# A change to a kernel

A Trainium2 kernel in raw Bass. Each change is traced through the code before it is run; then its result is given, and at the end why.

## The inputs

From the reference program:

~~~python
D_MODEL = 1024
BATCH = 1
SEQ = 512
DEPTH = 2
DEC_BATCH = 8
DEC_SEQ = 4
PAST_LEN = 4096
PAGE_SIZE = 128
D_MIX = 2 * D_MODEL
D_CONV = D_MIX // 2
D_SSD = D_MIX - D_CONV
SSD_HEAD_DIM = 64
SSD_HEADS = D_SSD // SSD_HEAD_DIM
SSD_GROUPS = 2
SSD_HEADS_PER_GROUP = SSD_HEADS // SSD_GROUPS
SSD_STATE = 128
SSD_CONV = 4
SSD_CHUNK = 128
SHORT_CONV = 3
D_XBC = D_SSD + 2 * SSD_GROUPS * SSD_STATE
D_IN_PROJ = 3 * D_CONV + D_SSD + D_XBC + SSD_HEADS
D_FF = 2816
N_EXPERTS = 8
TOP_K = 2
D_FF_EXPERT = D_FF // TOP_K
N_DENSE = (DEPTH + 1) // 2
N_MOE = DEPTH // 2
EPS = 1e-6
kernel_name = 'hymba_style_shortconv_ssd_hybrid_step'
~~~

The reference program's inputs, by name, type and shape:

~~~text
x_prompt: float32 [1, 512, 1024]
x_sample: float32 [8, 4, 1024]
c_prompt: float32 [1, 1024]
c_sample: float32 [8, 1024]
state_conva: float32 [2, 8, 2, 1024]
state_convb: float32 [2, 8, 3, 1536]
state_ssm: float32 [2, 8, 16, 64, 128]
ada_w: float32 [2, 1024, 6144]
ada_b: float32 [2, 6144]
norm_pre_mix: float32 [2, 1024]
norm_post_mix: float32 [2, 1024]
norm_pre_ffn: float32 [2, 1024]
norm_post_ffn: float32 [2, 1024]
w_in: float32 [2, 1024, 5648]
w_out: float32 [2, 2048, 1024]
conva_w: float32 [2, 3, 1024]
convb_w: float32 [2, 4, 1536]
convb_b: float32 [2, 1536]
dt_bias: float32 [2, 16]
a_log: float32 [2, 16]
d_skip: float32 [2, 16]
ssd_norm: float32 [2, 1024]
ffd_w_gate: float32 [1, 1024, 2816]
ffd_w_up: float32 [1, 1024, 2816]
ffd_w_down: float32 [1, 2816, 1024]
moe_router: float32 [1, 1024, 8]
moe_w_gate: float32 [1, 8, 1024, 1408]
moe_w_up: float32 [1, 8, 1024, 1408]
moe_w_down: float32 [1, 8, 1408, 1024]
~~~

## The kernel

This version passes the check below. Parts that the changes do not touch are left out, as marked.

~~~python
from contextlib import ExitStack
import numpy as np
import concourse.bass as bass
from concourse import mybir
ALU = mybir.AluOpType
ACT = mybir.ActivationFunctionType
F32 = mybir.dt.float32
F32R = mybir.dt.float32r
AX_X = mybir.AxisListType.X
P = 128
D = 1024
KT = D // P
# ... lines 13 to 15 left out
T = SEQ + NS
HALF = T // 2
DEPTH = 2
HEADS, HD, NST = 16, 64, 128
# ... lines 20 to 22 left out
CH = 128
NCH = SEQ // CH
XBC = 12
FT = 11
NE = 8
NEXP = (2, NE)
CAP = 256
CAPT = CAP // P
MAXU = (2 * T + NE * (CAP - 1)) // CAP
SLAB = KT * P
SLABMAX = FT * P
# ... lines 34 to 37 left out
MOD_AT = {(0, "pre_mix"): (4, 5), (0, "cum"): (6,), (0, "gate"): (7,), (0, "post_mix"): (8, 9), (0, "pre_ffn"): (10, 11),
# ... lines 39 to 48 left out
CONST, NCONST = columns(("tri", P), ("ident", P), ("ones", 1), ("tri_seq", NS), ("same_seq", NS), ("in_seq", NB),
                        ("eps", 1), ("before", NE * NE))
N_XBC, N_MIX, N_GU, N_DOWN = XBC, 4 * KT, 2 * FT, KT
EP = (N_GU + N_DOWN) // 2
LAYER_PAIRS = (N_XBC + N_MIX + 2 * KT) // 2 + NEXP[0] * EP
class Tally:
    def __init__(self, sem, engine):
        self.sem, self.engine, self.base, self.n = sem, engine, 0, 0
    def step(self, ins):
        ins.then_inc(self.sem, 1)
        self.n += 1
    def settle(self):
        self.engine.wait_ge(self.sem, self.base + self.n)
    def enter(self, i, each):
        outer = (self.base, self.n, each)
        self.base, self.n = self.base + self.n + i * each, 0
        return outer
    def leave(self, outer, times):
        base, n, each = outer
        assert self.n == each, (self.n, each)
        self.base, self.n = base, n + times * each
def hybrid_decoder(nc, xT, cT, pack, const, count, w_router, s_conva, s_convb, s_ssm, w_ada, w_xbc, w_mix, w_out, w_gu0, w_dn0, w_gu1,
                   w_dn1, yT, o_ap, o_bp, o_sp, o_as, o_bs, o_ss):
    x_spill = nc.dram_tensor("x_spill", [P, KT * T], F32).ap()
    w_gu, w_dn = (w_gu0, w_gu1), (w_dn0, w_dn1)
    with ExitStack() as ctx:
        def sb(name, shape, dt=F32, where=ctx):
            return where.enter_context(nc.sbuf_tensor(name, shape, dt))
        def sem(name):
            return ctx.enter_context(nc.semaphore(name))
# ... lines 79 to 91 stand in the diff
        h_hi = sb("h_hi", [P, KT, T], F32R)
        h_lo = sb("h_lo", [P, KT, T], F32R)
        xreg = sb("xreg", [P, KT * T])
        wreg = sb("wreg", [P, 6480])
        with ExitStack() as mixer:
# ... lines 97 to 100 left out
        with ExitStack() as experts:
            hid_hi = sb("hid_hi", [P, FT, T], F32R, experts)
            hid_lo = sb("hid_lo", [P, FT, T], F32R, experts)
            f = sb("f", [P, KT, T], F32, experts)
        with ExitStack() as routed:
            htok_hi = sb("htok_hi", [P, NCH + 1, D], F32R, routed)
            htok_lo = sb("htok_lo", [P, NCH + 1, D], F32R, routed)
            G = sb("G", [P, NCH + 1, CAP], F32R, routed)
            Gt = sb("Gt", [P, CAPT, T], F32R, routed)
            hidu_hi = sb("hidu_hi", [P, FT, CAP], F32R, routed)
            hidu_lo = sb("hidu_lo", [P, FT, CAP], F32R, routed)
            place = sb("place", [P, NCH + 1, NE], F32, routed)
            before_c = sb("before_c", [P, NCH + 2, NE], F32, routed)
            n_units = sb("n_units", [P, NE], F32, routed)
            end_unit = sb("end_unit", [P, NE], F32, routed)
            is_expert = sb("is_expert", [P, MAXU + 1, NE], F32, routed)
            of_unit = sb("of_unit", [P, MAXU + 1], F32, routed)
            first_of = sb("first_of", [P, MAXU + 1], F32, routed)
            own8 = sb("own8", [P, NCH + 1, NE], F32, routed)
            own_place = sb("own_place", [P, NCH + 1], F32, routed)
# ... lines 121 to 127 stand in the diff
            return cst[:, a:b]
        def prm(layer, name):
            a, b = PACK[name]
            return par[:, layer, a:b]
        def view(buf, at, *shape):
            v = buf[:, at:at + int(np.prod(shape))]
            if len(shape) == 2:
                v = v.rearrange("p (a b) -> p a b", a=shape[0])
            if len(shape) == 3:
                v = v.rearrange("p (a b c) -> p a b c", a=shape[0], b=shape[1])
            return v
# ... lines 139 to 142 left out
        def over(v, n):
            return v.unsqueeze(len(v.shape)).broadcast_to([*v.shape, n])
        ident, tri, ones = con("ident"), con("tri"), con("ones").to_broadcast([P, P])
# ... lines 146 to 151 left out
        S = view(xreg, 2048, GROUPS, GH * HD)
# ... lines 153 to 156 left out
        x_st = [raw[:, j // 2, SLAB + CH * (j % 2):SLAB + CH * (j % 2 + 1)] for j in range(GT)]
        B_st = raw[:, 0, SLAB + 2 * CH:SLAB + 3 * CH]
        dA_st = raw[:, 1, SLAB + 2 * CH:SLAB + 2 * CH + GH]
# ... lines 160 to 163 left out
        S0 = view(wreg, 0, GROUPS, GH * HD)
        xe_s = view(wreg, 1024, D)
        Bt_s = view(wreg, 2048, 2 * NST)
        Bm = view(wreg, 2304, 2 * NST)
        ecum_s = view(wreg, 2560, HEADS, NS)
        yo_s = view(wreg, 3072, KT, NS)
        yd_s = view(wreg, 3328, KT, NS)
        ub = view(wreg, 3584, 3 + T)
        acc = view(wreg, 4131, T)
        gc_s = view(wreg, 4675, T)
        ya_f = view(wreg, 5219, T)
        dt_t = view(wreg, 5763, 5, HEADS)
        dA = view(wreg, 5843, 5, HEADS)
        cum = view(wreg, 5923, 5, HEADS)
        wend = view(wreg, 6003, 5, HEADS)
        dec = view(wreg, 6083, NCH, HEADS)
        dec_s = view(wreg, 6147, NB, HEADS)
        dA_s = view(wreg, 6275, NB, HEADS)
        nap = view(wreg, 6403, KT, 2)
        nbp = view(wreg, 6419, XBC, 3)
        expA = view(wreg, 6455, HEADS)
        sp_x = view(wreg, 4131, 5, HEADS)
        sp_e = view(wreg, 4211, 5, HEADS)
        sp_t = view(wreg, 4291, 5, HEADS)
        sp_l = view(wreg, 4371, 5, HEADS)
        sp_r = view(wreg, 4451, 5, HEADS)
        yb_t = (acc, ub[:, 0:T])
        rg = (gc_s, ya_f)
        sq = view(wreg, 0, KT, T)
        rstd = view(wreg, KT * T, T)
        ta = view(wreg, KT * T + T, T)
        tb = view(wreg, KT * T + 2 * T, T)
        smp = view(wreg, KT * T + 3 * T, KT, NS)
        f_routed = sq
# ... lines 198 to 203 stand in the diff
        pm = view(wreg, 1064, 5)
        rank = view(wreg, 1072, 5, NE)
        cmp = view(wreg, 1152, NE, NE)
        cmq = view(wreg, 1216, NE, NE)
# ... lines 208 to 213 stand in the diff
        taken = [sem("taken0"), sem("taken1")]
        ada_landed = [sem("ada_landed0"), sem("ada_landed1")]
        ada_used = sem("ada_used")
# ... lines 217 to 237 left out
        hidhi_ready, hid_ready = sem("hidhi_ready"), sem("hid_ready")
        logits_done, router_x, router_e, comb_ready = (sem("logits_done"), sem("router_x"), sem("router_e"),
                                                       sem("comb_ready"))
# ... lines 241 to 247 stand in the diff
        yehi_ready, ye_ready, scattered = sem("yehi_ready"), sem("ye_ready"), sem("scattered")
        f_added, units_over = sem("f_added"), sem("units_over")
        FIRST, USES = [], []
        pair = 0
        for L in range(DEPTH):
            FIRST.append({"xbc": pair, "mix": pair + N_XBC // 2, "outA": pair + (N_XBC + N_MIX) // 2,
                          "outB": pair + (N_XBC + N_MIX + KT) // 2, "exp": pair + (N_XBC + N_MIX) // 2 + KT})
# ... lines 255 to 260 left out
        def mod_bank(place, n):
            return {"cum": 6, "gate": 4, "post_ffn": 4 + n % 2}.get(place, 6 + n % 2)
        def sums(idx):
# ... lines 264 to 269 stand in the diff
            sp.dma_start(cst[:, :], const).then_inc(params_in, 16)
            sp.dma_start(par[:, :, :].rearrange("p l n -> p (l n)"), pack).then_inc(params_in, 16)
            sp.dma_start(router[:, :], w_router).then_inc(params_in, 16)
            sp.dma_start(xreg[:, :], xT).then_inc(x_in, 16)
            def load_pair(m, src, cols):
                for s in range(2):
                    sp.wait_ge(lo_split, m * 2 + s + 1)
                    sp.dma_start(raw[:, s, 0:cols], src(s)).then_inc(raw_landed[s], 16)
            for L in range(DEPTH):
                first = FIRST[L]
                with sp.Fori(0, N_XBC // 2) as i:
                    load_pair(i + first["xbc"], lambda s: w_xbc[L, i * 2 + s], SLAB)
                with sp.Fori(0, N_MIX // 2) as i:
                    load_pair(i + first["mix"], lambda s: w_mix[L, i * 2 + s], SLAB)
                with sp.Fori(0, KT) as i:
                    load_pair(i + first["outA"], lambda s: w_out[L, i * 2 + s], SLAB)
                def expert(u, e):
                    with sp.Fori(0, FT) as j:
                        load_pair(u * EP + j + first["exp"], lambda s: w_gu[L][e, j * 2 + s], SLAB)
                    with sp.Fori(0, N_DOWN // 2) as j:
                        load_pair(u * EP + j + (FT + first["exp"]), lambda s: w_dn[L][e, j * 2 + s], SLABMAX)
                if L == 0:
                    with sp.Fori(0, NEXP[0]) as e:
                        expert(e, e)
                else:
# ... lines 295 to 301 stand in the diff
        @block.gpsimd
        def _(pool):
            def ada_load(n):
                for q in range(4):
                    pool.wait_ge(ada_used, n * 4 + (q + 1))
                    pool.dma_start(adaw[:, q % 2, :], w_ada[n, q]).then_inc(ada_landed[q % 2], 16)
# ... lines 308 to 312 left out
            for L in range(DEPTH):
# ... lines 314 to 327 left out
                with pool.Fori(0, KT) as i:
                    pool.wait_ge(chunk_pe, i + (KT * L + 1))
                    for j in range(GT):
                        nc.gpsimd.tensor_copy(x_st[j], mix[:, (i % 2) * GT + j, bass.ds((i // 2) * CH, CH)])
                    nc.gpsimd.tensor_copy(B_st, mix[:, i % 2 + B0, bass.ds((i // 2) * CH, CH)])
                    nc.gpsimd.tensor_copy(dA_st, dA[:, i // 2, bass.ds((i % 2) * GH, GH)]).then_inc(staged, 1)
                    pool.wait_ge(chunk_act, i * 2 + (1 + 2 * KT * L))
                    nc.gpsimd.tensor_tensor(Ce, Ce, mix[:, i % 2 + C0, bass.ds((i // 2) * CH, CH)].unsqueeze(
                        1).broadcast_to([P, GH, CH]), ALU.mult).then_inc(chunk_Ce, 1)
# ... lines 337 to 342 left out
                ada_loads(L, "gate")
# ... lines 344 to 355 left out
                pool.dma_start(z.rearrange("p k t -> p (k t)"), x_spill if L else xT).then_inc(x_back, 16)
                ada_loads(L, "post_mix")
                ada_loads(L, "pre_ffn")
# ... lines 359 to 365 stand in the diff
                ada_loads(L, "post_ffn")
# ... lines 367 to 378 stand in the diff
                st.settle()
                nc.scalar.activation(to, to, ACT.Exp, scale=-0.5).then_inc(rstd_ready, 1)
            def modulate(L, nth, shift):
                act.wait_ge(smp_ready, 2 * L + nth + 1)
                nc.scalar.copy(h_hi[:, :, SEQ:T], smp).then_inc(hhi_ready, 1)
                base = (2 * L + nth) * KT
                outer = None
                with act.Fori(0, KT) as k:
                    outer = st.enter(k, 1)
# ... lines 388 to 390 left out
                    st.settle()
                    nc.scalar.copy(h_hi[:, k, 0:SEQ], sq[:, k, 0:SEQ]).then_inc(hhi_ready, 1)
                st.leave(outer, KT)
            act.wait_ge(params_in, 64)
            nc.scalar.activation(cond[:, :, :], cond[:, :, :], ACT.Silu).then_inc(cond_ready, 1)
            for s in range(2):
                hi(0, s, SLAB)
            act.wait_ge(x_in, 16)
            for L in range(DEPTH):
                first = FIRST[L]
# ... lines 401 to 406 left out
                act.wait_ge(dt_x, 2 * L + 1)
                st.step(nc.scalar.activation(expA, prm(L, "a_log"), ACT.Exp))
                st.settle()
# ... lines 410 to 415 stand in the diff
                        used(i + first["xbc"], s)
                        act.wait_ge(conv_done, t + (1 + (XBC + KT) * L))
                        nc.scalar.copy(halves(ub[:, 3:3 + T]), bank(s)).then_inc(taken[s], 1)
                        hi(i + (first["xbc"] + 1), s, SLAB)
                        act.wait_ge(conv_done, t + (2 + (XBC + KT) * L))
                        nc.scalar.activation(mix[:, t, :], acc, ACT.Silu).then_inc(xbc_ready, 1)
# ... lines 422 to 430 left out
                with act.Fori(0, KT) as i:
                    mA, mB = i * 2 + first["mix"], i * 2 + (first["mix"] + 1)
                    used(mA, 0)
                    nc.scalar.copy(halves(gc_s), bank(0)).then_inc(taken[0], 1)
                    hi(mB, 0, SLAB)
# ... lines 436 to 439 left out
                    used(mA, 1)
                    hi(mB, 1, SLAB)
                    act.wait_ge(taken[0], mB + 2)
                    nc.scalar.copy(ya_hi[:, i, :], ya_f).then_inc(yahi_ready, 1)
                    hi(mB + 1, 0, SLAB)
                    used(mB, 1)
# ... lines 446 to 451 stand in the diff
                    act.wait_ge(gy_ready, k + (KT * L + 1))
                    nc.scalar.activation(mix[:, k + XBC, :], mix[:, k, :], ACT.Square).then_inc(sq_ready, 1)
                for g in range(GROUPS):
                    make_rstd(NORMS * L + GATE + g, D // GROUPS, rg[g])
                act.wait_ge(state_out, 16 * (L + 1))
                with act.Fori(0, KT // 2) as i:
                    for s in range(2):
                        used(i + first["outA"], s)
                        nc.scalar.copy(halves(x[:, i * 2 + s, :]), bank(s)).then_inc(taken[s], 1)
                        hi(i + (first["outA"] + 1), s, SLAB)
                        act.wait_ge(ybf_ready, i * 2 + (s + 1 + KT * L))
                        nc.scalar.copy(h_hi[:, i * 2 + s, :], yb_t[s]).then_inc(ybhi_ready, 1)
# ... lines 464 to 467 left out
                def second_half(i, ahead):
                    for s in range(2):
                        used(i + first["outB"], s)
                        if ahead:
                            hi(i + (first["outB"] + 1), s, SLAB)
                        act.wait_ge(taken[s], i + (first["outB"] + 2))
# ... lines 474 to 480 left out
                    nc.scalar.activation(sq[:, k, :], x[:, k, :], ACT.Square).then_inc(sq_ready, 1)
                make_rstd(NORMS * L + PRE_FFN, D, rstd)
                modulate(L, 1, 3 * KT)
# ... lines 484 to 501 stand in the diff
                        with act.Fori(0, N_DOWN // 2 - 1) as j:
                            for s in range(2):
                                used(m0 + FT + j, s)
                                hi(m0 + FT + 1 + j, s, SLABMAX)
                        for s in range(2):
                            used(m0 + (EP - 1), s)
                            hi(m0 + EP, s, SLAB)
                else:
                    for c in range(NCH + 1):
                        rows = CH if c < NCH else NS
                        for part, to in enumerate((htok_hi, htok_lo)):
                            act.wait_ge(tok_turned, 2 * c + part + 1)
                            nc.scalar.copy(to[0:rows, c, :].rearrange("p (a b) -> p a b", a=2),
                                           ps[0:rows, 2 * part:2 * part + 2, :]).then_inc(tok_taken, 1)
                    act.wait_ge(table_ready, 1)
                    n = act.value_load(units[0:1, 0:1], min_val=1, max_val=MAXU)
                    def ye_upper(u, k, s):
                        act.wait_ge(y_turned, u * KT + (k + 1))
                        nc.scalar.activation(ye_hi[:, s, :].rearrange("p (c f) -> p c f", c=CAPT)[:, 0, :],
                                             ps[:, 2 * s + 1, 0:P], ACT.Copy, scale=cj[:, 0:1])
# ... lines 522 to 528 stand in the diff
                            nc.scalar.copy(hu_hi[:, 2 * q:2 * q + 2, :],
# ... lines 530 to 556 stand in the diff
                for k in range(KT):
                    if L == 0:
                        act.wait_ge(taken[k % 2], first["exp"] + EP * NEXP[0] - (N_DOWN // 2) + k // 2 + 2)
                        nc.scalar.activation(sq[:, k, :], f[:, k, :], ACT.Square).then_inc(sq_ready, 1)
                    else:
                        nc.scalar.activation(f[:, k, :], f_routed[:, k, :], ACT.Square).then_inc(sq_ready, 1)
                make_rstd(NORMS * L + POST_FFN, D, rstd)
        @block.vector
# ... lines 565 to 573 stand in the diff
            def link(ins):
                st.step(ins)
                st.settle()
            def coefficients(L, gain, which, one):
# ... lines 578 to 585 left out
            def times_rstd_samples(src):
                link(v.tensor_tensor(smp, src[:, :, SEQ:T], rstd[:, SEQ:T].unsqueeze(1).broadcast_to([P, KT, NS]),
                                     ALU.mult))
                link(v.tensor_tensor(by_seq(smp), by_seq(smp), over(coef[:, :, 1:NM], TS), ALU.mult))
            def modulate(L, nth, idx, gain, shift, scale):
# ... lines 591 to 601 left out
                link(v.tensor_tensor(h_lo[:, :, SEQ:T], smp, h_hi[:, :, SEQ:T].bitcast(F32), ALU.subtract))
                with dve.Fori(0, KT) as k:
                    dve.wait_ge(hhi_ready, k + (base * (KT + 1) + 2))
                    v.tensor_tensor(h_lo[:, k, 0:SEQ], sq[:, k, 0:SEQ], h_hi[:, k, 0:SEQ].bitcast(F32), ALU.subtract
                                    ).then_inc(h_ready, 1)
            def residual(L, idx, gain, gate, src, old, scaled):
                coefficients(L, gain, gate, False)
                dve.wait_ge(rstd_ready, NORMS * L + idx + 1)
                times_rstd_samples(src)
                link(v.tensor_tensor(x[:, :, SEQ:T], smp, old[:, :, SEQ:T], ALU.add))
                with dve.Fori(0, KT) as k:
                    outer = st.enter(k, 1)
                    link(v.tensor_tensor(scaled[:, k, 0:SEQ], src[:, k, 0:SEQ], rstd[:, 0:SEQ], ALU.mult))
                    v.scalar_tensor_tensor(x[:, k, 0:SEQ], scaled[:, k, 0:SEQ], coef[:, k, 0:1], old[:, k, 0:SEQ],
                                           ALU.mult, ALU.add).then_inc(x_ready, 1)
                st.leave(outer, KT)
            def convolve(weights, taps, i, windows, tails, bias, before):
# ... lines 619 to 623 left out
                st.settle()
                for j in range(taps):
                    w = weights[:, bass.ds(i + j * n, 1)]
# ... lines 627 to 630 left out
                    else:
                        st.settle()
# ... lines 633 to 638 left out
            dve.sem_inc(lo_split, PRIME)
# ... lines 640 to 647 left out
            def ada_take(L, n, g, b):
                dve.wait_ge(ada_used, n * 4 + (4 + PRIME))
# ... lines 650 to 654 left out
                v.tensor_tensor(mod[:, L, bass.ds(g * 4, 4), :], modT[:, :, 0:NM],
                                over(prm(L, "ada_b")[:, bass.ds(g * 4, 4)], NM), ALU.add).then_inc(ada_out, 1)
# ... lines 657 to 660 left out
            with dve.Fori(0, 4) as n:
                outer = st.enter(n, 4)
                ada_take(0, n, n, 6)
            st.leave(outer, 4)
            for L in range(DEPTH):
                first = FIRST[L]
# ... lines 667 to 694 left out
                v.tensor_tensor(dA_s[0:NS], dA[0:NS, NCH:NCH + 1, :].broadcast_to([NS, NB, HEADS]),
                                over(con("in_seq")[0:NS], HEADS), ALU.mult).then_inc(dA_ready, 1)
                dve.wait_ge(windows_in, 32 * (L + 1))
                with dve.Fori(0, N_XBC // 2) as i:
                    outer = st.enter(i, 2 * 9)
                    for s in range(2):
                        t = i * 2 + s
                        dve.wait_ge(taken[s], i + (first["xbc"] + 2))
# ... lines 703 to 739 left out
                with dve.Fori(0, KT) as i:
                    outer = st.enter(i, 7 + 7 + 2 + 2 + 3)
# ... lines 742 to 759 left out
                    v.tensor_tensor(E, E, cbm.unsqueeze(1).broadcast_to([P, GH, CH]), ALU.mult).then_inc(chunk_G, 1)
# ... lines 761 to 815 left out
                for s in range(2):
                    dve.wait_ge(taken[s], first["outB"] + 1)
                def second_half(i, ahead):
                    for s in range(2):
# ... lines 820 to 822 left out
                        if ahead:
                            lo(i + (first["outB"] + 1), s, SLAB)
# ... lines 825 to 832 left out
                if L:
# ... lines 834 to 839 left out
                    v.tensor_tensor(pr, pr, over(pm, NE), ALU.subtract).then_inc(router_x, 1)
# ... lines 841 to 843 left out
                    link(v.tensor_tensor(pr, pr, over(pm, NE), ALU.mult))
                    before = con("before").rearrange("p (e j) -> p e j", e=NE)
                    with dve.Fori(0, NCH + 1) as c:
                        outer = st.enter(c, 5)
                        other = pr[:, bass.ds(c, 1), :].broadcast_to([P, NE, NE])
                        own = pr[:, c, :].unsqueeze(2).broadcast_to([P, NE, NE])
# ... lines 850 to 854 left out
                    st.leave(outer, NCH + 1)
# ... lines 856 to 859 left out
                    link(v.tensor_tensor(comb[:, :, :], comb[:, :, :], over(pm, NE), ALU.mult))
                    v.tensor_scalar(rank, rank, 1.0, None, ALU.mult).then_inc(chosen, 1)
                    dve.wait_ge(chosen, 1)
                    dve.wait_ge(iota_in, 16)
# ... lines 864 to 868 left out
                    for c in range(NCH + 1):
                        link(v.tensor_tensor(before_c[:, c + 1, :], before_c[:, c, :],
                                             ps[:, 7, 128 + NE * c:128 + NE * (c + 1)], ALU.add))
                    total = before_c[:, NCH + 1, :]
                    link(v.tensor_scalar(n_units[:, :], total, 0.0, None, ALU.is_gt))
                    for c in range(1, -(-T // CAP)):
                        link(v.tensor_scalar(end_unit[:, :], total, float(c * CAP), None, ALU.is_gt))
                        link(v.tensor_tensor(n_units[:, :], n_units[:, :], end_unit[:, :], ALU.add))
                    link(v.tensor_tensor(cmp, before, n_units[:, :].unsqueeze(1).broadcast_to([P, NE, NE]), ALU.mult))
                    link(v.tensor_reduce(end_unit[:, :], cmp, axis=AX_X, op=ALU.add))
                    link(v.tensor_scalar(own8[:, 0, :], end_unit[:, :], float(CAP), None, ALU.mult))
                    link(v.tensor_tensor(before_c[:, 0:NCH + 1, :], before_c[:, 0:NCH + 1, :],
                                         own8[:, 0:1, :].broadcast_to([P, NCH + 1, NE]), ALU.add))
# ... lines 882 to 885 left out
                    link(v.tensor_tensor(is_expert[:, :, :], end_unit[:, :].unsqueeze(1).broadcast_to([P, MAXU + 1, NE]),
                                         over(iota[:, 0:MAXU + 1], NE), ALU.is_gt))
                    link(v.tensor_reduce(of_unit[:, :], is_expert[:, :, :], axis=AX_X, op=ALU.add))
                    link(v.tensor_scalar(of_unit[:, :], of_unit[:, :], -1.0, float(NE), ALU.mult, ALU.add))
                    link(v.tensor_tensor(is_expert[:, :, :], over(of_unit[:, :], NE),
                                         iota[:, 0:NE].unsqueeze(1).broadcast_to([P, MAXU + 1, NE]), ALU.is_equal))
                    link(v.tensor_scalar(first_of[:, :], iota[:, 0:MAXU + 1], -float(CAP), None, ALU.mult))
                    st.step(v.tensor_copy(units[:, 0:1], end_unit[:, NE - 1:NE]))
                    v.tensor_copy(units[:, 1:MAXU + 2], of_unit[:, :]).then_inc(table_ready, 1)
# ... lines 895 to 911 stand in the diff
                        m0, tiles = e * EP + first["exp"], e * FT
                        with dve.Fori(0, FT - 1) as j:
                            gate_up(m0, tiles, j, SLAB, halves(ta), halves(tb), bank(1), hid_hi, hid_lo)
                        gate_up(m0, tiles, FT - 1, SLABMAX, halves(ta), halves(tb), bank(1), hid_hi, hid_lo)
                        def down(j, cols):
                            for s in range(2):
                                dve.wait_ge(hid_ready, tiles + (FT + 1))
                                used(m0 + FT + j, s)
                                f_k = halves(f[:, j * 2 + s, :])
                                v.tensor_tensor(f_k, f_k, bank(s), ALU.add).then_inc(taken[s], 1)
                                lo(m0 + FT + 1 + j, s, cols)
                            ada_take(1, e * (N_DOWN // 2) + j + NG // 2, e * (N_DOWN // 2) + j, 6)
                        with dve.Fori(0, N_DOWN // 2 - 1) as j:
                            outer = st.enter(j, 4)
                            down(j, SLABMAX)
                        st.leave(outer, N_DOWN // 2 - 1)
                        down(N_DOWN // 2 - 1, SLAB)
                    st.leave(outer2, NEXP[0])
                    residual(L, POST_FFN, "post_ffn", 5, f[:, :, :], x, sq)
                else:
                    ut = Tally(unit_steps, dve)
                    def make_places(u):
                        for src, to in ((comb, own_comb), (place, own_place)):
                            ut.step(v.tensor_tensor(own8[:, :, :], src[:, :, :],
                                                    is_expert[:, bass.ds(u, 1), :].broadcast_to([P, NCH + 1, NE]),
                                                    ALU.mult))
                            ut.settle()
                            ut.step(v.tensor_reduce(to[:, :], own8[:, :, :], axis=AX_X, op=ALU.add))
                            ut.settle()
# ... lines 941 to 947 stand in the diff
                        for c in range(CAPT):
                            ins = v.scalar_tensor_tensor(ye_lo[:, s, c * P:(c + 1) * P], ps[:, 2 * s + 1, c * P:(c + 1) * P],
                                                         cj[:, c:c + 1], ye_hi[:, s, c * P:(c + 1) * P].bitcast(F32),
                                                         ALU.mult, ALU.subtract)
                        ins.then_inc(ye_ready, 1)
                    def add(u, k, s):
                        dve.wait_ge(scattered, u * KT + (k + 1))
                        dve.wait_ge(f_added, u * KT + PRIME)
                        f_k = halves(f_routed[:, k, :])
                        v.tensor_tensor(f_k, f_k, ps[:, 4 + 2 * s:6 + 2 * s, 0:HALF], ALU.add).then_inc(f_added, 1)
                    dve.sem_inc(f_added, PRIME)
                    make_places(0)
                    dve.wait_ge(table_ready, 1)
                    n = dve.value_load(units[0:1, 0:1], min_val=1, max_val=MAXU)
                    with dve.Fori(0, n) as u:
                        outer = ut.enter(u, 5)
                        m0, tiles = u * EP + first["exp"], (u + NEXP[0]) * FT
                        for q in range(KT // 2):
                            dve.wait_ge(lo_gathered, u * (KT // 2) + (q + 1))
# ... lines 967 to 994 stand in the diff
                    v.memset(own8[:, :, :], 0.0).then_inc(units_over, 1)
                    dve.wait_ge(units_over, 1)
                    residual(L, POST_FFN, "post_ffn", 5, f_routed, x, f[:, :, :])
                ada_takes(L, "post_ffn")
        @block.tensor
        def _(pe):
            mm = nc.tensor.matmul
            def slab(m, s, kt, a_hi, a_lo):
                pe.wait_ge(lo_split, m * 2 + (s + 1 + PRIME))
                pe.wait_ge(taken[s], m + 1)
                n = 0
                for k in range(kt):
                    for w, a in ((whi, a_hi), (whi, a_lo), (wlo, a_hi)):
# ... lines 1008 to 1012 left out
            def ada_group(n, b, strict=True):
                pe.wait_ge(ada_out, n + (1 if strict else 0))
                for q in range(4):
                    pe.wait_ge(ada_landed[q % 2], n * 32 + (16 * (q // 2) + 16))
                    for k in range(2):
                        ins = mm(ps[0:32, b, :], cond[:, 2 * q + k, :], adaw[:, q % 2, 512 * k:512 * (k + 1)],
# ... lines 1019 to 1023 left out
            def sums_of(L, idx, src, ks, base):
                to = sums(idx)
                for n, k in enumerate(ks):
                    pe.wait_ge(sq_ready, 5 * KT * L + base + n + 1)
                    for half in range(2):
                        ins = mm(to[:, half, :], ones, src(k)[:, half * HALF:(half + 1) * HALF], start=(n == 0),
                                 stop=(n == len(ks) - 1))
                ins.then_inc(stat_done, 1)
            def by_token(to, n, weights):
                for c in range(NCH + 1):
                    rows = CH if c < NCH else NS
                    for part in range(2):
                        h = (h_hi, h_lo)[part]
                        for k in range(KT):
                            ins = mm(to[0:rows, n * c:n * (c + 1)], h[:, k, c * CH:c * CH + rows].bitcast(F32),
# ... lines 1039 to 1041 left out
            pe.sem_inc(slabs_used, PRIME)
            pe.sem_inc(ada_used, PRIME)
# ... lines 1044 to 1047 left out
            for L in range(DEPTH):
                first = FIRST[L]
# ... lines 1050 to 1055 left out
                with pe.Fori(0, N_XBC // 2) as i:
                    for s in range(2):
                        slab(i + first["xbc"], s, KT, h_hi, h_lo)
# ... lines 1059 to 1062 left out
                mm(ps[0:NS, 7, 128:144], con("tri_seq")[0:NS], dA[0:NS, NCH, :], start=True, stop=True)
                mm(ps[0:NS, 7, 144:160], con("same_seq")[0:NS], dA[0:NS, NCH, :], start=True, stop=True)
# ... lines 1065 to 1090 left out
                with pe.Fori(0, NCH) as c:
                    for g in range(GROUPS):
# ... lines 1093 to 1114 left out
                        for h in range(GH):
                            a = HD * (h % 2)
                            to = ps[a:a + HD, 7, (h // 2) * CH:(h // 2 + 1) * CH]
# ... lines 1118 to 1128 left out
                ada_groups(L, "gate")
# ... lines 1130 to 1146 left out
                if L == 0:
                    with pe.Fori(0, NEXP[0]) as e:
                        m0 = e * EP + first["exp"]
# ... lines 1150 to 1152 left out
                        with pe.Fori(0, N_DOWN // 2) as j:
                            for s in range(2):
                                pe.wait_ge(hid_ready, e * FT + (FT + 1))
# ... lines 1156 to 1161 left out
                by_token(ps[:, 7, :], NE, router).then_inc(logits_done, 1)
# ... lines 1163 to 1181 left out
                def unit_slab(m, s, kt, a_hi, a_lo):
                    pe.wait_ge(lo_split, m * 2 + (s + 1 + PRIME))
# ... lines 1184 to 1191 left out
                with pe.Fori(0, n_of) as u:
                    m0 = u * EP + first["exp"]
                    pe.wait_ge(G_ready, u + 1)
# ... lines 1195 to 1198 left out
                    ins.then_inc(G_turned, 1)
                    for q in range(KT // 2):
                        for part, (tok, gathered, gone) in enumerate(((htok_hi, hi_gathered, hi_taken),
                                                                      (htok_lo, lo_gathered, lo_taken))):
                            if q < 2:
                                pe.wait_ge(f_added, u * KT + PRIME)
# ... lines 1205 to 1228 left out
                    def turn(j, s):
                        pe.wait_ge(taken[s], m0 + FT + j + 2)
# ... lines 1231 to 1245 left out
                    def down(j, s):
                        pe.wait_ge(hid_ready, (u + (NEXP[0] + 1)) * FT + 1)
                        unit_slab(m0 + FT + j, s, FT, hidu_hi, hidu_lo)
# ... lines 1249 to 1262 left out
def kernel(**inputs):
# ... lines 1264 to 1266 left out
    def tiles(w):
# ... lines 1268 to 1279 left out
    for L in range(DEPTH):
        cols = [by_feature(a["ada_b"][L]), by_feature(a["norm_pre_mix"][L]), by_feature(a["norm_post_mix"][L]),
# ... lines 1282 to 1294 left out
    count = np.ascontiguousarray(np.broadcast_to(np.arange(CAP, dtype=np.float32), (P, CAP)))
# ... lines 1296 to 1298 left out
    def gate_up(wg, wu):
        g, u = tiles(wg), tiles(wu)
        return np.stack([g, u], 2).reshape(g.shape[0], -1, P, D)
# ... lines 1302 to 1325 left out
        "w_dn1": tiles(a["moe_w_down"][0]),
# ... lines 1327 to 1346 left out
~~~

## The check

Each version is built for the chip and then run in the instruction-level simulator with its race detector on. The run must end, and the outputs must be finite and agree with the reference within bounds. A version can fail by a data race, a semaphore race, a deadlock, NaN or inf, wrong values, a read of memory that it has not written, or a refusal by the build. The simulator fills memory that was never written with NaN and refuses most reads of bytes that still belong to an earlier tile.

## Change 1, to the kernel above

~~~diff
--- before.py
+++ after.py
@@ -79,13 +79,17 @@
         raw = sb("raw", [P, 2, SLABMAX])
         whi = sb("whi", [P, 2, SLABMAX], F32R)
         wlo = sb("wlo", [P, 2, SLABMAX], F32R)
-        adaw = sb("adaw", [P, 2, SLAB])
+        with ExitStack() as conditioning:
+            adaw = sb("adaw", [P, 2, SLAB], F32, conditioning)
+        with ExitStack() as conditioned:
+            raw_b0 = sb("raw_b0", [P, 2 * SLAB], F32, conditioned)
         cst = sb("cst", [P, NCONST])
         par = sb("par", [P, DEPTH, NPACK])
         cond = sb("cond", [P, KT, 32])
         modT = sb("modT", [P, 4, 32])
         router = sb("router", [P, KT * NE])
         mod = sb("mod", [P, DEPTH, MODS, NM])
+        warm = sb("warm", [P, 1])
         coef = sb("coef", [P, KT, NM])
         comb = sb("comb", [P, 5, NE])
         usb = sb("usb", [P, XBC, NB, 3 + TS])
@@ -121,7 +125,7 @@
             own_comb = sb("own_comb", [P, NCH + 1], F32, routed)
             cj = sb("cj", [P, CAPT], F32, routed)
             units = sb("units", [P, MAXU + 2], mybir.dt.int32, routed)
-            iota = sb("iota", [P, CAP], F32, routed)
+            raw_b1 = sb("raw_b1", [P, SLABMAX], F32, routed)
         ps = ctx.enter_context(nc.psum_tensor("ps", [P, 8, 512], F32))
         def con(name):
             a, b = CONST[name]
@@ -198,6 +202,7 @@
         ta_u = view(wreg, KT * T, CAP)
         tb_u = view(wreg, KT * T + CAP, CAP)
         yu = view(wreg, KT * T + 2 * CAP, 2, CAP)
+        iota = view(wreg, KT * T + 4 * CAP, CAP)
         hu_hi, hu_lo = h_hi[:, :, 0:CAP], h_lo[:, :, 0:CAP]
         ye_hi, ye_lo = h_hi[:, 0:2, HALF:HALF + CAP], h_lo[:, 0:2, HALF:HALF + CAP]
         pr = view(wreg, 1024, 5, NE)
@@ -208,6 +213,7 @@
         PRIME = 2
         params_in, x_in = sem("params_in"), sem("x_in")
         raw_landed = [sem("raw_landed0"), sem("raw_landed1")]
+        raw_landed_b = [sem("raw_landed_b0"), sem("raw_landed_b1")]
         hi_split = sem("hi_split")
         lo_split = sem("lo_split")
         slabs_used = sem("slabs_used")
@@ -241,7 +247,8 @@
         y_out, staged, units_free = sem("y_out"), sem("staged"), sem("units_free")
         iota_in, chosen, counted, table_ready = sem("iota_in"), sem("chosen"), sem("counted"), sem("table_ready")
         tok_turned, tok_taken = sem("tok_turned"), sem("tok_taken")
-        unit_steps, G_ready, G_turned, Gt_ready = sem("unit_steps"), sem("G_ready"), sem("G_turned"), sem("Gt_ready")
+        unit_steps, act_unit_steps = sem("unit_steps"), sem("act_unit_steps")
+        G_ready, G_turned, Gt_ready = sem("G_ready"), sem("G_turned"), sem("Gt_ready")
         hi_gathered, lo_gathered = sem("hi_gathered"), sem("lo_gathered")
         hi_taken, lo_taken = sem("hi_taken"), sem("lo_taken")
         cj_done, cj_ready, y_turned = sem("cj_done"), sem("cj_ready"), sem("y_turned")
@@ -264,6 +271,10 @@
             b = 4 + 2 * (idx % 2)
             return ps[:, b:b + 2, 0:HALF]
         block = ctx.enter_context(nc.Block())
+        def unit_raw(u, odd, i, s):
+            if odd:
+                return (raw_b0, raw_b1)[s][:, 0:SLABMAX], raw_landed_b[s], u * (16 * (EP // 2)) + (i * 16 + 16)
+            return raw[:, s, :], raw_landed[s], u * (16 * (EP - EP // 2)) + (i * 16 + (FIRST[1]["exp"] * 16 + 16))
         @block.sync
         def _(sp):
             sp.dma_start(cond[:, :, :].rearrange("p k b -> p (k b)"), cT).then_inc(params_in, 16)
@@ -295,7 +306,20 @@
                     sp.wait_ge(table_ready, 1)
                     n = sp.value_load(units[0:1, 0:1], min_val=1, max_val=MAXU)
                     with sp.Fori(0, n) as u:
-                        expert(u, sp.value_load(units[0:1, bass.ds(u + 1, 1)], min_val=0, max_val=NE - 1))
+                        e = sp.value_load(units[0:1, bass.ds(u + 1, 1)], min_val=0, max_val=NE - 1)
+                        m0 = u * EP + first["exp"]
+                        def load_for_unit(m, odd, i, src, cols, back=2):
+                            for s in range(2):
+                                to, landed, _ = unit_raw(u, odd, i, s)
+                                sp.wait_ge(lo_split, m * 2 + (s + 1 + PRIME - 2 * back))
+                                sp.dma_start(to[:, 0:cols], src(s)).then_inc(landed, 16)
+                        load_for_unit(m0, 0, 0, lambda s: w_gu1[e, s], SLAB, 1)
+                        with sp.Fori(0, FT // 2) as i:
+                            load_for_unit(m0 + i * 2 + 1, 1, i, lambda s: w_gu1[e, i * 4 + (2 + s)], SLAB)
+                            load_for_unit(m0 + i * 2 + 2, 0, i + 1, lambda s: w_gu1[e, i * 4 + (4 + s)], SLAB)
+                        for j in range(N_DOWN // 2):
+                            load_for_unit(m0 + FT + j, (FT + j) % 2, (FT + j) // 2, lambda s: w_dn1[e, j * 2 + s],
+                                          SLABMAX)
             sp.wait_ge(x_ready, DEPTH * 2 * KT)
             sp.dma_start(yT, xreg[:, :]).then_inc(y_out, 16)
             sp.wait_ge(y_out, 16)
@@ -359,7 +383,7 @@
                 pool.wait_ge(windows_out, 64 * (L + 1))
                 if L:
                     pool.wait_ge(x_ready, (2 * L + 1) * KT)
-                    pool.dma_start(iota[:, :], count).then_inc(iota_in, 16)
+                    pool.dma_start(iota, count).then_inc(iota_in, 16)
                 if L == 0:
                     with pool.Fori(0, N_DOWN) as n:
                         ada_load(n + NG // 2)
@@ -367,12 +391,16 @@
         @block.scalar
         def _(act):
             st = Tally(act_steps, act)
-            def hi(m, s, cols):
-                act.wait_ge(raw_landed[s], m * 16 + 16)
+            def hi(m, s, cols, where=None):
+                src, landed, value = where or (raw[:, s, :], raw_landed[s], m * 16 + 16)
+                act.wait_ge(landed, value)
                 act.wait_ge(slabs_used, m * 2 + (s + 1))
-                nc.scalar.copy(whi[:, s, 0:cols], raw[:, s, 0:cols]).then_inc(hi_split, 1)
+                nc.scalar.copy(whi[:, s, 0:cols], src[:, 0:cols]).then_inc(hi_split, 1)
             def used(m, s):
                 act.wait_ge(slabs_used, m * 2 + (s + 1 + PRIME))
+            def load_silu():
+                st.step(nc.scalar.activation(warm[:, :], con("eps"), ACT.Silu))
+                st.settle()
             def make_rstd(idx, n, to):
                 act.wait_ge(stat_done, idx + 1)
                 st.step(nc.scalar.activation(halves(to), sums(idx % NORMS), ACT.Ln, scale=1.0 / n, bias=con("eps")))
@@ -410,6 +438,7 @@
                 nc.scalar.activation(sp_e, sp_e, ACT.Exp).then_inc(dt_e, 1)
                 act.wait_ge(dt_x, 2 * L + 2)
                 nc.scalar.activation(sp_l, sp_t, ACT.Ln).then_inc(dt_e, 1)
+                load_silu()
                 with act.Fori(0, N_XBC // 2) as i:
                     for s in range(2):
                         t = i * 2 + s
@@ -446,6 +475,7 @@
                     nc.scalar.copy(halves(mix[:, i + XBC, :]), bank(1)).then_inc(taken[1], 1)
                     hi(mB + 1, 1, SLAB)
                 act.wait_ge(taken[1], first["outA"] + 1)
+                load_silu()
                 with act.Fori(0, KT) as k:
                     nc.scalar.activation(mix[:, k + XBC, :], mix[:, k + XBC, :], ACT.Silu).then_inc(gz_ready, 1)
                 with act.Fori(0, KT) as k:
@@ -484,18 +514,21 @@
                 if L:
                     act.wait_ge(router_x, 1)
                     nc.scalar.activation(pr, pr, ACT.Exp).then_inc(router_e, 1)
-                def gate_up(m0, j, cols, ta, tb, gate, hid):
+                def gate_up(m0, j, cols, ta, tb, gate, hid, where=lambda s: None):
                     m = m0 + j
+                    hi(m + 1, 0, cols, where(0))
                     used(m, 0)
                     nc.scalar.activation(ta, gate, ACT.Silu).then_inc(taken[0], 1)
-                    hi(m + 1, 0, cols)
-                    used(m, 1)
-                    hi(m + 1, 1, cols)
+                    if cols == SLAB:
+                        hi(m + 1, 1, cols, where(1))
                     act.wait_ge(taken[1], m + 2)
                     nc.scalar.copy(hid[:, j, :], tb).then_inc(hidhi_ready, 1)
+                    if cols != SLAB:
+                        hi(m + 1, 1, cols, where(1))
                 if L == 0:
                     with act.Fori(0, NEXP[0]) as e:
                         m0 = e * EP + first["exp"]
+                        load_silu()
                         with act.Fori(0, FT - 1) as j:
                             gate_up(m0, j, SLAB, halves(ta), tb, bank(0), hid_hi)
                         gate_up(m0, FT - 1, SLABMAX, halves(ta), tb, bank(0), hid_hi)
@@ -522,7 +555,9 @@
                         nc.scalar.activation(ye_hi[:, s, :].rearrange("p (c f) -> p c f", c=CAPT)[:, 1, :],
                                              ps[:, 2 * s + 1, P:2 * P], ACT.Copy, scale=cj[:, 1:2]
                                              ).then_inc(yehi_ready, 1)
+                    ut = Tally(act_unit_steps, act)
                     with act.Fori(0, n) as u:
+                        ut.enter(u, 1)
                         m0 = u * EP + first["exp"]
                         for q in range(KT // 2):
                             act.wait_ge(hi_gathered, u * (KT // 2) + (q + 1))
@@ -530,27 +565,30 @@
                                            ps[:, 4 + q % 2, :].rearrange("p (k t) -> p k t", k=2)
                                            ).then_inc(hi_taken, 1)
                             if q < 2:
-                                hi(m0, q, SLAB)
+                                hi(m0, q, SLAB, unit_raw(u, 0, 0, q))
                         act.wait_ge(G_turned, u + 1)
                         for c in range(CAPT):
                             nc.scalar.copy(Gt[:, c, 0:SEQ], ps[:, 2 * c + 1, :]).then_inc(Gt_ready, 1)
-                        with act.Fori(0, FT - 1) as j:
-                            gate_up(m0, j, SLAB, ta_u, tb_u, ps[:, 0, 0:CAP], hidu_hi)
-                        gate_up(m0, FT - 1, SLABMAX, ta_u, tb_u, ps[:, 0, 0:CAP], hidu_hi)
+                        ut.step(nc.scalar.activation(warm[:, :], con("eps"), ACT.Silu))
+                        ut.settle()
+                        with act.Fori(0, FT // 2) as i:
+                            for odd in range(2):
+                                gate_up(m0, i * 2 + odd, SLAB, ta_u, tb_u, ps[:, 0, 0:CAP], hidu_hi,
+                                        lambda s: unit_raw(u, 1 - odd, i + odd, s))
+                        gate_up(m0, FT - 1, SLABMAX, ta_u, tb_u, ps[:, 0, 0:CAP], hidu_hi,
+                                lambda s: unit_raw(u, 1, FT // 2, s))
                         def down(j, head, ahead):
                             for s in range(2):
                                 m = m0 + FT + j
                                 used(m, s)
                                 nc.scalar.copy(yu[:, s, :], ps[:, 2 * s, 0:CAP]).then_inc(taken[s], 1)
                                 if ahead:
-                                    hi(m + 1, s, SLABMAX)
+                                    hi(m + 1, s, SLABMAX, unit_raw(u, (FT + j + 1) % 2, (FT + j + 1) // 2, s))
                                 if s or not head:
                                     ye_upper(u, j * 2 + s - 1, 1 - s)
                         act.wait_ge(cj_ready, u + 1)
-                        down(0, True, True)
-                        with act.Fori(1, N_DOWN // 2 - 1) as j:
-                            down(j, False, True)
-                        down(N_DOWN // 2 - 1, False, False)
+                        for j in range(N_DOWN // 2):
+                            down(j, j == 0, j < N_DOWN // 2 - 1)
                         ye_upper(u, KT - 1, 1)
                 if L:
                     act.wait_ge(units_over, 1)
@@ -565,9 +603,10 @@
         def _(dve):
             st = Tally(dve_steps, dve)
             v = nc.vector
-            def lo(m, s, cols):
+            def lo(m, s, cols, where=None):
                 dve.wait_ge(hi_split, m * 2 + (s + 1))
-                v.tensor_tensor(wlo[:, s, 0:cols], raw[:, s, 0:cols], whi[:, s, 0:cols].bitcast(F32), ALU.subtract
+                src = where[0] if where else raw[:, s, :]
+                v.tensor_tensor(wlo[:, s, 0:cols], src[:, 0:cols], whi[:, s, 0:cols].bitcast(F32), ALU.subtract
                                 ).then_inc(lo_split, 1)
             def used(m, s):
                 dve.wait_ge(slabs_used, m * 2 + (s + 1 + PRIME))
@@ -895,17 +934,20 @@
                     link(v.memset(f_routed, 0.0))
                 else:
                     link(v.memset(f[:, :, :], 0.0))
-                def gate_up(m0, tiles, j, cols, ta, tb, up, hi_of, lo_of):
+                def gate_up(m0, tiles, j, cols, ta, tb, up, hi_of, lo_of, where=lambda s: None):
                     m = m0 + j
+                    lo(m + 1, 0, cols, where(0))
                     dve.wait_ge(taken[0], m + 2)
-                    lo(m + 1, 0, cols)
                     used(m, 1)
                     dve.wait_ge(hid_ready, tiles + j + 1)
                     v.tensor_tensor(tb, up, ta, ALU.mult).then_inc(taken[1], 1)
-                    lo(m + 1, 1, cols)
+                    if cols == SLAB:
+                        lo(m + 1, 1, cols, where(1))
                     dve.wait_ge(hidhi_ready, tiles + j + 1)
                     v.tensor_tensor(lo_of[:, j, :], tb if len(tb.shape) == 2 else tb.rearrange("p a b -> p (a b)"),
                                     hi_of[:, j, :].bitcast(F32), ALU.subtract).then_inc(hid_ready, 1)
+                    if cols != SLAB:
+                        lo(m + 1, 1, cols, where(1))
                 if L == 0:
                     with dve.Fori(0, NEXP[0]) as e:
                         outer2 = st.enter(e, 4 * N_DOWN // 2)
@@ -941,7 +983,7 @@
                         ut.step(v.tensor_scalar(own_place[:, :], own_place[:, :], first_of[:, bass.ds(u, 1)], None,
                                                 ALU.add))
                         ut.settle()
-                        v.tensor_tensor(G[:, :, :], iota[:, :].unsqueeze(1).broadcast_to([P, NCH + 1, CAP]),
+                        v.tensor_tensor(G[:, :, :], iota.unsqueeze(1).broadcast_to([P, NCH + 1, CAP]),
                                         over(own_place[:, :], CAP), ALU.is_equal).then_inc(G_ready, 1)
                     def ye_rest(u, k, s):
                         dve.wait_ge(yehi_ready, u * KT + (k + 1))
@@ -967,28 +1009,29 @@
                             v.tensor_copy(hu_lo[:, 2 * q:2 * q + 2, :],
                                           ps[:, 6 + q % 2, :].rearrange("p (k t) -> p k t", k=2)).then_inc(lo_taken, 1)
                             if q < 2:
-                                lo(m0, q, SLAB)
+                                lo(m0, q, SLAB, unit_raw(u, 0, 0, q))
                         dve.wait_ge(cj_done, u + 1)
                         v.tensor_copy(Gt[:, :, SEQ:T], ps[:, 6, 0:CAPT * NS].rearrange("p (c t) -> p c t", c=CAPT))
                         v.tensor_copy(cj[:, :], ps[:, 6, 128:128 + CAPT]).then_inc(cj_ready, 1)
-                        with dve.Fori(0, FT - 1) as j:
-                            gate_up(m0, tiles, j, SLAB, ta_u, tb_u, ps[:, 2, 0:CAP], hidu_hi, hidu_lo)
-                        gate_up(m0, tiles, FT - 1, SLABMAX, ta_u, tb_u, ps[:, 2, 0:CAP], hidu_hi, hidu_lo)
+                        with dve.Fori(0, FT // 2) as i:
+                            for odd in range(2):
+                                gate_up(m0, tiles, i * 2 + odd, SLAB, ta_u, tb_u, ps[:, 2, 0:CAP], hidu_hi, hidu_lo,
+                                        lambda s: unit_raw(u, 1 - odd, i + odd, s))
+                        gate_up(m0, tiles, FT - 1, SLABMAX, ta_u, tb_u, ps[:, 2, 0:CAP], hidu_hi, hidu_lo,
+                                lambda s: unit_raw(u, 1, FT // 2, s))
                         dve.wait_ge(G_ready, u + 1)
                         make_places(u + 1)
                         def down(j, head, ahead):
                             for s in range(2):
                                 if ahead:
-                                    lo(m0 + FT + 1 + j, s, SLABMAX)
+                                    lo(m0 + FT + 1 + j, s, SLABMAX, unit_raw(u, (FT + j + 1) % 2, (FT + j + 1) // 2, s))
                                 if s or not head:
                                     ye_rest(u, j * 2 + s - 1, 1 - s)
                                 if not head:
                                     add(u, j * 2 + s - 2, s)
                         dve.wait_ge(cj_ready, u + 1)
-                        down(0, True, True)
-                        with dve.Fori(1, N_DOWN // 2 - 1) as j:
-                            down(j, False, True)
-                        down(N_DOWN // 2 - 1, False, False)
+                        for j in range(N_DOWN // 2):
+                            down(j, j == 0, j < N_DOWN // 2 - 1)
                         ye_rest(u, KT - 1, 1)
                         for s in range(2):
                             add(u, KT - 2 + s, s)
~~~

### Trace

1. The hunks in order.
- Allocation: `adaw` moves into a closed stack `conditioning`; `raw_b0` [P, 2048] goes into a closed stack `conditioned`; `warm` [P,1] is new.
- `routed`: `iota` is replaced by `raw_b1` [P, 1408]; `iota` becomes a view of `wreg`.
- Semaphores `raw_landed_b` and `act_unit_steps` are new; `unit_raw` picks buffer, semaphore and value.
- sync: unit loads alternate between `raw` and `raw_b0/raw_b1`, with `back`.
- gpsimd: the `iota` DMA target.
- scalar: `hi` takes `where`; `load_silu` is called at four places (xbc, gate, the layer-0 expert loop, and an inline form in the unit loop); `gate_up` is reordered; `down` is unrolled.
- vector: `lo` and `gate_up` likewise; `down` is unrolled.

2. Sizes, taking NS = 8·4 = 32 and T = 544. `raw`, `whi`, `wlo`: 2·1408·4 = 11264 bytes each, 33792 together. `adaw` 8192. `h_hi` + `h_lo` 34816. `xreg` 17408. `wreg` 25920. Sum 120128. `experts`: 2·23936 + 17408 = 65280. `routed`: 40960 + 5120 + 4352 + 22528, about 72960 before small tensors. If all were held at once the total would be 258368, above the roughly 208 KiB (212992 bytes) that the Trainium skill gives as usable per partition. So leaving an `ExitStack` really returns its bytes, and `experts` and `routed` share addresses.

3. Does that hold for the new stacks? `with ExitStack() as conditioning: adaw = sb(..., conditioning)` leaves the block on the next line, so 8192 bytes come back, and `raw_b0` can take them. Then `conditioned` is left as well, before `cst = sb("cst", [P, NCONST])`. In the passing code only PSUM is allocated after the three closed stacks. Here `cst`, `par`, `cond`, `modT`, `router`, `mod`, `warm` and more SBUF tensors follow. They are opened on `ctx` and live for the whole kernel. The bytes freed by `adaw` lie directly after `wlo` and are the next ones available.

4. What covers them? NCONST = 128+128+1+32+32+8+1+64 = 394 words, 1576 bytes, so `cst` fits wholly inside `adaw`'s slot 0 (4096 bytes per slot). `par` follows. NPACK is left out, so the exact end is unknown, but `cst` alone suffices.

5. Is anything ordering the two writers? sync issues `sp.dma_start(cst[:, :], const).then_inc(params_in, 16)` without a wait. gpsimd's `ada_load` has `pool.wait_ge(ada_used, n * 4 + (q + 1))` and then writes `adaw[:, q % 2, :]`. For n=0, q=0 the wait is for 1, and `pe.sem_inc(ada_used, PRIME)` supplies 2 at the start. q=0 and q=1 therefore pass on the priming alone. That wait carries nothing about `params_in`. The Trainium skill (DMA page) says nothing orders two DMAs except a completion semaphore. Lines 308 to 312 could hide a pool wait on `params_in`; even so, the adaw DMA would then overwrite `ident`, `tri`, `eps` and `ones` that other engines read later with no dependence on it. Either way there is a conflict over the same bytes.

6. `raw_b0`: first written by `load_for_unit(m0 + i*2 + 1, 1, ...)` in layer 1. It lies over the same `cst` bytes, so the unit loads would collide too: `load_silu`'s inline form reads `con("eps")` inside the unit loop. This is the same fault met later.

7. Buffer rotation. EP = 15, so slabs 0..14 of a unit: even in `raw` (8), odd in `raw_b` (7). `back=2` waits lo_split ≥ 2m+s−1, which is lo(m−2,s) with PRIME 2. `back=1` for m0 waits 2m0+s+1, lo(m0−1,s); slab 14 of the prior unit is in `raw`, so this is needed and present. Landed values: u=0, i=0 odd waits 16; u=1 odd starts at 112+16. Even: 128 per unit above FIRST·16. For j=10 the ahead slab is 11, odd, i=5 = `FT // 2`. These agree.

8. `gate_up`: does moving `hi(m+1, 0)` ahead deadlock? It waits slabs_used ≥ 2m+3, and `used(m, 0)` waits the same number. lo(m+1,0) waits only for hi. `hi(m+1,1)` waits 2m+4, slab (m,1), which PE finishes without needing tb. In the SLABMAX trip it sits after `hidhi_ready`, and DVE places its lo likewise. No cycle closes.

9. `iota` at 4352+1024 = 5376..5632 of `wreg`; `yu` ends at 5376, `rstd` at 4896, `smp` starts at 5984. It overlaps `ta`/`tb`, whose printed uses are in layer 0. The DMA waits x_ready ≥ 24, after layer 1's post-mix residual. No printed conflict.

10. `load_silu` in `with act.Fori(0, NEXP[0]) as e:` does `st.step` and `st.settle` with no `st.enter`. The Python body is traced once: `st.n` grows by 1, but the loop runs twice and `act_steps` grows by 2. From then on every settle is one short. In `make_rstd(NORMS * L + POST_FFN, ...)` of layer 0, the Ln is the next step and its expected value N is already held before it completes. `nc.scalar.activation(to, to, ACT.Exp, scale=-0.5)` then reads `rstd` unordered after the Ln writes it. The Trainium skill (VectorE page) measured a same-engine read-after-write without a semaphore as stale, a ScalarE accumulator output used as the next `scale` included, so queue order is no cure. The inline step in the unit loop does use `ut.enter(u, 1)`; the loop in layer 0 has no such line.

11. Weighing. Two faults follow from the printed lines. Met first is the overlay of `cst` on `adaw`: the initial constant DMA and the first conditioning-weight DMA write the same SBUF bytes with no ordering. Later comes the miscounted tally, again an unordered write and read of `rstd`. Both lead to a data race; wrong values or a semaphore complaint would be reached only behind these. The forecast is a data race at the start of the kernel.

Verdict before the run: it fails with a data race (chance of passing: 4 in 100).

### Result

The version failed with a data race.

~~~text
RaceCondition: Single-core race (core 0)
WRITE(adaw) without proper synchronization with prior op WRITE(cst) that updates params_in to 32, but this WRITE only waited on params_in >= 0. Both are SDMA packets (numbered per (queue, engine) ring, over the whole run, in the order their producers registered them): prior is packets on HWDGE queue of SP (qSPDynamicHW) engines 0,1,2,3,4,5,6,7,8,9,10,11,12,13,14,15 (#1 on engine 0); current is packets on SWDGE queue 0 (qPoolDynamic) engines 0,1,2,3,4,5,6,7,8,9,10,11,12,13,14,15 (#0 on engine 0): different DMA queues, and nothing but a waited semaphore orders packets across queues. Remedy: wait [cut]
Prior Instruction I-53 :  SP DMACopy out=[dt.float32@cst_set:[[394, 128], [1, 394]]] in=[dt.float32@const_set:[[394, 128], [1, 394]]] queue=qSPDynamicHW mode=Copy oob_is_err=True cce_op=AluOpType.bypass single_packet=False ant_dge_precooked=True  update:S[params_in]+=16
Current Instruction I-548 :  PL DMACopy out=[dt.float32@adaw_set:[[2048, 128], [1, 1024]], R64[Pool_bcreg0_lo:Pool_bcreg0_hi]] in=[dt.float32@w_ada_set:R[Pool_tmp_546][[1024, 128], [1, 1024]], R64[Pool_bcreg0_lo:Pool_bcreg0_hi]] queue=qPoolDynamic mode=Copy oob_is_err=True cce_op=AluOpType.bypass single_packet=False ant_dge_precooked=False  update:S[ada_landed0]+=16
~~~

## Trying a fix

Steps 3 to 5 found it: I-53 writes `cst` and raises `params_in` to 32, and I-548 writes `adaw` over it after waiting for 0. `adaw`'s bytes must stay held, shared only with `raw_b0`. Step 10's uncounted `load_silu` in the layer 0 expert loop is mended too.

~~~diff
--- before.py
+++ after.py
@@ -80,8 +80,6 @@
         whi = sb("whi", [P, 2, SLABMAX], F32R)
         wlo = sb("wlo", [P, 2, SLABMAX], F32R)
-        with ExitStack() as conditioning:
-            adaw = sb("adaw", [P, 2, SLAB], F32, conditioning)
-        with ExitStack() as conditioned:
-            raw_b0 = sb("raw_b0", [P, 2 * SLAB], F32, conditioned)
+        adaw = sb("adaw", [P, 2, SLAB])
+        raw_b0 = adaw[:, :, :].rearrange("p a b -> p (a b)")
         cst = sb("cst", [P, NCONST])
         par = sb("par", [P, DEPTH, NPACK])
@@ -529,4 +527,5 @@
                     with act.Fori(0, NEXP[0]) as e:
                         m0 = e * EP + first["exp"]
+                        outer = st.enter(e, 1)
                         load_silu()
                         with act.Fori(0, FT - 1) as j:
@@ -540,4 +539,5 @@
                             used(m0 + (EP - 1), s)
                             hi(m0 + EP, s, SLAB)
+                    st.leave(outer, NEXP[0])
                 else:
                     for c in range(NCH + 1):
~~~

`adaw` keeps its 8192 bytes for the whole kernel, so `cst` and `par` lie elsewhere, and the view has exactly 2048 words. Its unit loads follow `table_ready`, likely after the last `ada_take`. The tally now counts both expert trips. The printed tensors come to about 210000 of about 212,800 bytes before `par`, whose size is left out; it likely fits. Space, and an earlier user of `iota`'s or `raw_b1`'s bytes, are the remaining risks. Chance of passing: 80 in 100.

The patched version passed the check.

The run confirms that the patched version builds, fits and passes; it was not run on a chip. The patch cures both faults and adds no wait. `raw_b0` still shares `adaw`'s 8192 bytes, as the change intended; only the two closed stacks are given up. The tally hunks were not tested alone. The room for `par` and the place of the last `ada_take` were guesses at left-out lines.

## Why change 1 failed

Steps 3 to 5 explain the overlay. The deciding rule, which the message states, is that across DMA queues a DMA's write is ordered after an earlier DMA's write only by a waited semaphore. Before the change, `adaw` kept its own bytes for the whole kernel, so no such wait was needed. A chip would be harmed, since either order destroys `adaw` weights or constants still needed.

The trace in hindsight. The forecast was right. Steps 3 and 4 and the two unordered writes of step 5 decided it and hold. Step 5 states its rule too broadly: within one ring a later packet's write does come after an earlier packet's read. Here both accesses are writes, on different queues, so the conclusion stands. The result settles the doubt in step 5 about the left-out pool lines: no wait on `params_in` covers the first load into `adaw`. How far `par` reaches rested on the left-out NPACK.

Step 10's second fault, `load_silu` in a two-trip loop without `enter`, was not run on its own. The patched version has `outer = st.enter(e, 1)` and `st.leave(outer, NEXP[0])`, which remove it. Step 6's later collision was likewise not run.

To carry over. When a buffer is moved into a stack that closes early so another can reuse its bytes, check which allocation comes next and how long it lives, and whether each write to the shared bytes is ordered against the other buffer's writes and reads that it could destroy; between two DMA writes on different queues that takes a waited semaphore. When a counted step is added inside a loop, check that the loop's count is entered and left.
